# Reordering of the token-sum splits, one product copy, the head-sum rounding and the second head's low parts across the scalar and vector engine streams in the GLA phase

A Trainium2 kernel in raw Bass, reviewed for correctness before it was run.

## The reference

~~~python
import jax, jax.numpy as jnp
from jax import lax
import numpy as np
D_MODEL = 1024
BATCH = 1
SEQ = 512
DEPTH = 2
N_META = 16
EXPAND = 2
D_INNER = EXPAND * D_MODEL
N_A = DEPTH // 2
N_B = DEPTH - N_A
GLA_HEADS = 4
GLA_DK_TOTAL = D_INNER // 2
GLA_HEAD_K = GLA_DK_TOTAL // GLA_HEADS
GLA_HEAD_V = D_INNER // GLA_HEADS
GLA_GATE_RANK = 16
GLA_GATE_NORMALIZER = 16.0
GLA_CHUNK = 16
GLA_IN_COLS = 2 * GLA_DK_TOTAL + D_INNER + GLA_GATE_RANK + D_INNER
FOX_HEADS = 16
FOX_HEAD_DIM = D_INNER // FOX_HEADS
FOX_BLOCK = 128
FOX_IN_COLS = 2 * D_INNER
KV_COLS = 2 * D_INNER + FOX_HEADS
RMS_EPS = 1e-6
NEG_INF = -1e30
kernel_name = "gla_fox_yoco_meta_hybrid"
def rmsnorm(x, g):
    xf = x.astype(jnp.float32)
    y = xf * lax.rsqrt(jnp.mean(xf * xf, axis=-1, keepdims=True) + RMS_EPS)
    return (y * g.astype(jnp.float32)).astype(x.dtype)
def gla_chunked(q, k, v, log_a):
    B, L, H, dk = q.shape
    dv = v.shape[-1]
    n_chunks = L // GLA_CHUNK
    def to_chunks(t):
        return t.reshape(B, n_chunks, GLA_CHUNK, H, t.shape[-1]).transpose(1, 0, 3, 2, 4)
    qc, kc, vc, gc = to_chunks(q), to_chunks(k), to_chunks(v), to_chunks(log_a.astype(jnp.float32))
    causal = jnp.tril(jnp.ones((GLA_CHUNK, GLA_CHUNK), dtype=bool))
    def step(S, inp):
        qn, kn, vn, gn = inp
        b = jnp.cumsum(gn, axis=-2)
        b_last = b[..., -1:, :]
        q_dec = qn * jnp.exp(b)
        k_inv = kn * jnp.exp(-b)
        k_rem = kn * jnp.exp(b_last - b)
        attn = jnp.where(causal, jnp.einsum('bhik,bhjk->bhij', q_dec, k_inv), 0.0)
        o = jnp.einsum('bhij,bhjv->bhiv', attn, vn) + jnp.einsum('bhik,bhkv->bhiv', q_dec, S)
        S = jnp.exp(b_last[..., 0, :])[..., None] * S + jnp.einsum('bhjk,bhjv->bhkv', k_rem, vn)
        return S, o
    S0 = jnp.zeros((B, H, dk, dv), jnp.float32)
    _, o = lax.scan(step, S0, (qc, kc, vc, gc))
    return o.transpose(1, 0, 3, 2, 4).reshape(B, L, H, dv).astype(v.dtype)
def gla_layer(h, norm_g, w_in, w_gate_up, b_gate, head_norm_g, w_out):
    B, L, _ = h.shape
    proj = rmsnorm(h, norm_g) @ w_in
    o1 = GLA_DK_TOTAL
    o2 = 2 * GLA_DK_TOTAL
    o3 = o2 + D_INNER
    o4 = o3 + GLA_GATE_RANK
    q, k, v, g_low, r = jnp.split(proj, [o1, o2, o3, o4], axis=-1)
    log_a = jax.nn.log_sigmoid((g_low @ w_gate_up + b_gate).astype(jnp.float32)) / GLA_GATE_NORMALIZER
    q = q.reshape(B, L, GLA_HEADS, GLA_HEAD_K) * (GLA_HEAD_K ** -0.5)
    k = k.reshape(B, L, GLA_HEADS, GLA_HEAD_K)
    v = v.reshape(B, L, GLA_HEADS, GLA_HEAD_V)
    log_a = log_a.reshape(B, L, GLA_HEADS, GLA_HEAD_K)
    o = gla_chunked(q, k, v, log_a)
    o = rmsnorm(o, head_norm_g).reshape(B, L, D_INNER)
    return h + (o * jax.nn.silu(r)) @ w_out
def fox_shared_kv(h, kv_norm_g, w_kv, b_forget):
    B, L, _ = h.shape
    proj = rmsnorm(h, kv_norm_g) @ w_kv
    k, v, f_logit = jnp.split(proj, [D_INNER, 2 * D_INNER], axis=-1)
    k = k.reshape(B, L, FOX_HEADS, FOX_HEAD_DIM).transpose(0, 2, 1, 3)
    v = v.reshape(B, L, FOX_HEADS, FOX_HEAD_DIM).transpose(0, 2, 1, 3)
    log_f = jax.nn.log_sigmoid((f_logit + b_forget).astype(jnp.float32))
    cum = jnp.cumsum(log_f, axis=1).transpose(0, 2, 1)
    return k, v, cum
def fox_layer(h, norm_g, w_in, w_out, k, v, cum):
    B, L, _ = h.shape
    q, r = jnp.split(rmsnorm(h, norm_g) @ w_in, 2, axis=-1)
    q = q.reshape(B, L, FOX_HEADS, FOX_HEAD_DIM).transpose(0, 2, 1, 3) * (FOX_HEAD_DIM ** -0.5)
    bounds = [0, N_META] + list(range(N_META + FOX_BLOCK, L + 1, FOX_BLOCK))
    outs = []
    for start, end in zip(bounds[:-1], bounds[1:]):
        s = jnp.einsum('bhqd,bhkd->bhqk', q[:, :, start:end], k[:, :, :end]).astype(jnp.float32)
        s = s + cum[:, :, start:end, None] - cum[:, :, None, :end]
        causal = jnp.arange(start, end)[:, None] >= jnp.arange(end)[None, :]
        p = jax.nn.softmax(jnp.where(causal, s, NEG_INF), axis=-1)
        outs.append(jnp.einsum('bhqk,bhkd->bhqd', p.astype(v.dtype), v[:, :, :end]))
    o = jnp.concatenate(outs, axis=2).transpose(0, 2, 1, 3).reshape(B, L, D_INNER)
    return h + (o * jax.nn.silu(r)) @ w_out
def setup_inputs(seed: int = 0) -> dict:
    key = jax.random.key(seed)
    ks = jax.random.split(key, 16)
    f32 = jnp.float32
    nrm = lambda k, shape, scale: jax.random.normal(k, shape, f32) * scale
    return {
        "x": nrm(ks[0], (BATCH, SEQ, D_MODEL), 1.0),
        "meta_tokens": nrm(ks[1], (N_META, D_MODEL), 1.0),
        "norm_g": 1.0 + nrm(ks[2], (DEPTH, D_MODEL), 0.02),
        "gla_w_in": nrm(ks[3], (N_A, D_MODEL, GLA_IN_COLS), D_MODEL ** -0.5),
        "gla_w_gate_up": nrm(ks[4], (N_A, GLA_GATE_RANK, GLA_DK_TOTAL), GLA_GATE_RANK ** -0.5),
        "gla_b_gate": nrm(ks[5], (N_A, GLA_DK_TOTAL), 0.02),
        "gla_head_norm_g": 1.0 + nrm(ks[6], (N_A, GLA_HEAD_V), 0.02),
        "gla_w_out": nrm(ks[7], (N_A, D_INNER, D_MODEL), 0.5 * D_INNER ** -0.5),
        "kv_norm_g": 1.0 + nrm(ks[8], (D_MODEL,), 0.02),
        "fox_w_kv": nrm(ks[9], (D_MODEL, KV_COLS), D_MODEL ** -0.5),
        "fox_b_forget": nrm(ks[10], (FOX_HEADS,), 0.02),
        "fox_w_in": nrm(ks[11], (N_B, D_MODEL, FOX_IN_COLS), D_MODEL ** -0.5),
        "fox_w_out": nrm(ks[12], (N_B, D_INNER, D_MODEL), 0.5 * D_INNER ** -0.5),
        "final_norm_g": 1.0 + nrm(ks[13], (D_MODEL,), 0.02),
    }
def reference(x, meta_tokens, norm_g, gla_w_in, gla_w_gate_up, gla_b_gate, gla_head_norm_g,
              gla_w_out, kv_norm_g, fox_w_kv, fox_b_forget, fox_w_in, fox_w_out, final_norm_g):
    B = x.shape[0]
    meta = jnp.broadcast_to(meta_tokens[None].astype(x.dtype), (B, N_META, D_MODEL))
    h = jnp.concatenate([meta, x], axis=1)
    k_sh = v_sh = cum_sh = None
    for layer in range(DEPTH):
        if layer < N_A:
            h = gla_layer(h, norm_g[layer], gla_w_in[layer], gla_w_gate_up[layer], gla_b_gate[layer],
                          gla_head_norm_g[layer], gla_w_out[layer])
        else:
            if layer == N_A:
                k_sh, v_sh, cum_sh = fox_shared_kv(h, kv_norm_g, fox_w_kv, fox_b_forget)
            j = layer - N_A
            h = fox_layer(h, norm_g[layer], fox_w_in[j], fox_w_out[j], k_sh, v_sh, cum_sh)
    h = rmsnorm(h, final_norm_g)
    return h[:, N_META:]
_drawn_inputs = setup_inputs
def setup_inputs(seed=0):
    import zlib
    import numpy as np
    out = dict(_drawn_inputs(seed))
    spreads = {}
    factors = {'norm_g': 4.274,
     'gla_b_gate': 8.0,
     'gla_head_norm_g': 8.0,
     'kv_norm_g': 8.0,
     'fox_b_forget': 8.0,
     'final_norm_g': 2.746}
    for name, (base, spread) in spreads.items():
        noise = np.random.default_rng([zlib.crc32(name.encode()), seed]).standard_normal(out[name].shape)
        drawn = base * np.exp(spread * noise) if base else spread * noise
        out[name] = __import__('jax').numpy.asarray(drawn.astype(out[name].dtype))
    for name, factor in factors.items():
        out[name] = (out[name] * factor).astype(out[name].dtype)
    return out
~~~

## The kernel before

This version passed the check below.

Parts that the change does not touch are left out, as marked.

~~~python
import concourse.bass as bass
from concourse import mybir
from contextlib import ExitStack
F32 = mybir.dt.float32
F32R = mybir.dt.float32r
I32 = mybir.dt.int32
ALU = mybir.AluOpType
ACT = mybir.ActivationFunctionType
AX = mybir.AxisListType
P = 128
D_MODEL = 1024
D_INNER = 2 * D_MODEL
META = 16
SEQ = 512
T = META + SEQ
HALF = T // 2
KT = D_MODEL // P
BLK = 128
NBLK = SEQ // BLK
BANK = 512
CH = 1024
GLA_HEADS = 4
GLA_DK, GLA_DV = D_INNER // 2 // GLA_HEADS, D_INNER // GLA_HEADS
CT, VT = GLA_DK // P, GLA_DV // P
GLA_Q_SCALE = GLA_DK ** -0.5
GATE_NORM = 16.0
RANK = 16
FOX_HEADS = 16
FOX_Q_SCALE = (D_INNER // FOX_HEADS) ** -0.5
YT = D_INNER // P
EPS = 1e-6
LO_RING, HI_RING = 6, 4
AHEAD = 3
C_IDENT, C_BELOW, C_NEG, C_RESET = 0, 128, 256, 384
C_HEAD = C_RESET + T
C_ONES = C_HEAD + FOX_HEADS
C_ALL = C_ONES + P
G_NORM0, G_KV, G_NORM1, G_FIN, B_GATE, G_HEAD, B_F, V_ALL = 0, 8, 16, 24, 32, 40, 44, 45
OFF_W = [T - BLK * (j + 1) for j in range(NBLK)]
QJ_AT = [0, 400, 672, 816]
QJ_ALL = 832
SC_DIAG = [(6, 272), (5, 0), (6, 0), (7, 0)]
SC_OFF = [(4, 0), (5, 128), (6, 128), (7, 128)]
SC_LAST = (7, 144)
A_DIAG = [1072, 400, 800, 1200]
A_OFF = [0, 528, 928, 1328]
A_LAST = 1344
A_ALL = 1360
KEYS = [META + BLK * (b + 1) for b in range(NBLK)]
SUB_AT = [sum(KEYS[:b]) for b in range(NBLK)]
SUB_ALL = sum(KEYS)
PR_W = [BLK * (b + 2) for b in range(NBLK - 1)] + [T]
PT_AT = [(4, 0), (5, 0), (6, 0), (6, 288), (5, 416)]
PT_Q0 = [0, 96, 224, 352, 480]
AF_AT = [0, 512, 928, 1216, 1376]
AF_ALL = 1408
EXPS = ["qd", "kd", "q32", "k32", "q64", "k64", "kb", "qb", "eb", "qm", "km"]
DIFS = ["32", "64", "128", "end"]
MULS = ["q32", "q64", "qj3", "qj2", "qj1", "qj0", "qc2", "qc1", "qc0", "qm", "kd", "k32", "k64", "km"]
ROOTS = ["x", "h0", "h1", "h2", "h3", "x2"]
HS = SEQ // 2
VH = 4
S0, NS = 2, 15
PAIRS, QR = (3, 5), 6
SW = QR * P
WARM = 12
R_HI, R_MID, R_LO, R_ALL = 0, 32, 64, 64 + META
ROOT_AT, CUM_AT = 272, 432
FIRST_STRIPS = ["Q00", "Q01", "K00", "K01", "V00", "R00", "V01", "R01", "V02", "R02", "V03", "R03"]
GP = [(x, h) for h in range(1, GLA_HEADS) for x in "qkvrws"]
GP_STRIPS = {"q": ("Q", 0, 1), "k": ("K", 0, 1), "v": ("V", 1, 0), "r": ("R", 1, 0), "w": ("V", 3, 2), "s": ("R", 3, 2)}
GP_BANK = {1: 2, 6: 2, 7: 2, 2: 3, 5: 0, 3: 0, 4: 1}
GP_ORDER = []
# ... lines 74 to 76 left out
GP_AT = {x: i + 1 for i, x in enumerate(GP_ORDER)}
T_AT = {0: 1, 2: 2, 1: 3, 3: 4}
GP_OUT, GP_OUT_W = ("11", "22", "21", "12"), ("22", "21", "11", "12")
# ... lines 80 to 117 left out
JOBS = (["LOW"] + [j for h in range(GLA_HEADS) for j in gla_jobs(h)] + [f"W{d}" for d in range(KT)]
        + ["LOWF", "m0", "k0", "u0", "k1", "q0"] + [j for h in range(FOX_HEADS) for j in fox_step(h)] + ["w0", "w1", "w2", f"w{KT - 1}"])
JOB = {j: n for n, j in enumerate(JOBS)}
PLACE, BEFORE = {}, {}
# ... lines 122 to 149 left out
CHUNKS = (FIRST_STRIPS + [c for n in range(len(GP)) for c in pair_chunks(n)] + [f"W{d}{half}" for d in range(KT) for half in "ab"]
# ... lines 151 to 153 left out
CHUNK = {c: n for n, c in enumerate(CHUNKS)}
def loaded(c):
    return c[0] != "e" and not (c[0] == "s" and c[2] in "456") and not (c[0] == "p" and c[3] == "e")
LOADED = [c for c in CHUNKS if loaded(c)]
AT = {c: n for n, c in enumerate(LOADED)}
LOADS = [sum(loaded(CHUNKS[m]) for m in range(n % LO_RING, n + 1, LO_RING)) for n in range(len(CHUNKS))]
PRODUCTS = (1, 5, 2, 6, 7, 4, 3)
def made(h, product):
    return len(GP_ORDER) + len(PRODUCTS) * (h - S0) + PRODUCTS.index(product) + 1
OUTPUTS = ("11", "n5", "m", "22", "21", "12")
def output(h, name):
    return len(GP_OUT) * len(GP) + len(OUTPUTS) * (h - S0) + OUTPUTS.index(name) + 1
TAIL = ("7", "n1", "4", "n", "1", "m1", "2", "m", "5", "6", "3")
def tail_made(p, name):
    return len(GP_ORDER) + len(PRODUCTS) * (NS - S0) + len(TAIL) * p + TAIL.index(name) + 1
TAIL_OUT = ("4", "n", "2", "m", "1", "5", "u2", "u3", "21")
# ... lines 170 to 177 left out
def program(nc, xT, consts, vecs, w_low, w_up, w_all, w_f, out, rows_out):
    with ExitStack() as c:
        def sb(name, shape, dt=F32, on=c):
            return on.enter_context(nc.sbuf_tensor(name, shape, dt))
        def sem(name):
            return c.enter_context(nc.semaphore(name))
        psum = c.enter_context(nc.psum_tensor("psum", [P, 8 * BANK], F32))
# ... lines 185 to 212 left out
        zeros = sb("zeros", [P, P])
        th = sb("th", [P, 3, KT // 2, HALF], F32R)
        u3 = sb("u3", [P, HALF])
        with ExitStack() as one:
# ... lines 217 to 299 left out
        GP_X = {1: (part_of(xh, 0, 0), part_of(xl, 0, 0)), 2: (part_of(xh, 1, 0), part_of(xl, 1, 0)), 3: (part_of(xh, 1, 1), part_of(xl, 1, 1)),
                5: (th[:, 0], part_of(tl, 0, 0)), 6: (th[:, 1], part_of(tl, 0, 1)), 7: (th[:, 2], part_of(tl, 1, 0)),
                4: (part_of(xh, 0, 1), part_of(tl, 1, 1))}
        def four(ap):
# ... lines 304 to 358 left out
        TURNED = (PLACE["w2"], 6)
# ... lines 360 to 364 left out
        SPREAD, SUMMED = PLACE[f"w{KT - 1}"], (4, 5)
# ... lines 366 to 371 left out
        h_keep = nc.dram_tensor("h_keep", (P, KT, SEQ), F32, kind="Internal").ap()
        y_keep = nc.dram_tensor("y_keep", (NS - 1, P, SEQ), F32, kind="Internal").ap()
        sums = nc.dram_tensor("sums", (FOX_HEADS, T), F32, kind="Internal").ap()
# ... lines 375 to 486 left out
        def _(sp):
# ... lines 488 to 562 left out
            back = CHUNK[f"e{NS - 1}"] + LO_RING + 1
            keep = {CHUNK[f"W{d + 1}b"] + LO_RING: d for d in range(1, KT - 1)}
            keep.update({CHUNK["W1b"] + LO_RING: 0, CHUNK["k0"] + LO_RING: KT - 1})
            for n in range(4, len(CHUNKS)):
                if n in spread:
                    spread_sums(spread[n])
                if n == CHUNK["W2b"]:
                    sp.wait_ge(prod_done, len(GP_ORDER))
                    for d in range(KT):
                        sp.dma_start(hT[:, d, :], xT[:, d, :]).then_inc(h_loaded[d], 16)
                if n in keep:
                    d = keep[n]
                    sp.wait_ge(h_made, d + 1)
                    sp.dma_start(h_keep[:, d, :], hT[:, d, META:T]).then_inc(h_kept, 16)
# ... lines 577 to 680 left out
        def _(act):
# ... lines 682 to 851 left out
                    act.wait_ge(out_made, gp_out_at(pair("r" if v < 2 else "s", h), "12" if v % 2 else "21"))
                nc.scalar.activation(gsr[:, v % 2, :], gsr[:, v % 2, :], ACT.Silu).then_inc(silu_made, 1)
            def gla_square(h, v):
                done(act, f"A{h}{v}")
                if v >= 2:
                    act.wait_ge(hacc_made, 3 * h + v - 1)
                elif h:
                    act.wait_ge(hacc_made, 3 * h)
                    act.wait_ge(rstd_made, h + 1)
                else:
                    act.wait_ge(rstd_made, 1)
                nc.scalar.activation(sq[:, v % 2, :], joined(slot(f"A{h}{v}")), ACT.Square).then_inc(hsq_made, 1)
            def gla_scores_hi(h):
                act.wait_ge(score_done, h + 1)
                if h:
                    done(act, f"A{h - 1}3")
                nc.scalar.activation(g_hi[:, 0:400], bank(4, 0, 400), ACT.Copy).then_inc(ghi_made, 1)
                act.wait_ge(masked, 3 * h + 1)
                nc.scalar.activation(g_hi[:, 400:800], bank(5, 0, 400), ACT.Copy).then_inc(ghi_made, 1)
                act.wait_ge(masked, 3 * h + 2)
                nc.scalar.activation(g_hi[:, 800:1200], bank(6, 0, 400), ACT.Copy).then_inc(ghi_made, 1)
                act.wait_ge(masked, 3 * h + 3)
                nc.scalar.activation(g_hi[:, 1200:1344], bank(7, 0, 144), ACT.Copy).then_inc(ghi_made, 1)
                if h == 0:
                    act.wait_ge(stack_zeroed, 2)
                nc.scalar.activation(g_hi[R_LO:R_ALL, A_LAST:A_ALL], bank(7, 144, 160, 0, META), ACT.Copy)
                nc.scalar.activation(g_hi[R_HI:META, A_LAST:A_ALL], bank(7, 144, 160, 0, META), ACT.Copy).then_inc(ghi_made, 1)
            def head_sum_hi(h):
                act.wait_ge(hacc_made, 3 * h + 3)
                nc.scalar.activation(sum_parts[:, 0, :], acc[:], ACT.Copy).then_inc(sum_hi, 1)
            def y_high(h):
                act.wait_ge(score_done, GLA_HEADS)
                for i in range(4 * h, 4 * h + 4):
                    act.wait_ge(yn_made, i + 1)
                    nc.scalar.activation(y_hi[:, i, :], y[:, i, :], ACT.Copy).then_inc(yhi_made, 1)
            def keep(n, i):
                act.wait_ge(prod_done, GP_AT[((1, 6, 7)[i], n)])
                if n:
                    act.wait_ge(out_made, gp_out_at(n - 1, ("11", "12", "21")[i]))
                nc.scalar.activation((u1, u2, u3[:])[i], bank(GP_BANK[1], 0, HALF), ACT.Copy, scale=(1.0, 1.0, -1.0)[i]).then_inc(copied, 1)
            def s1_high(n):
                if n == len(GP):
                    return
                act.wait_ge(s1_sum, 16 * (n + 1))
                if n:
                    act.wait_ge(prod_done, GP_AT[(5, n - 1)])
                else:
                    done(act, "R03")
                nc.scalar.activation(gs1_hi, two(gs1(n)[0]), ACT.Copy).then_inc(s1hi_made, 1)
            def pair_high(n, x):
                split(CHUNK[f"p{n:02d}{x}"] if n < len(GP) else CHUNK["W0a" if x == "a" else "W0b"])
            def second_high(n):
                m = CHUNK[f"p{n:02d}e"]
                act.wait_ge(s2_sum, 16 * (n + 1))
                wait_chunk_used(act, m - HI_RING)
                nc.scalar.activation(w_hi[:, m % HI_RING, 0:CH // 2], raw[:, m % LO_RING, 0:CH // 2], ACT.Copy).then_inc(s1hi_made, 1)
            def token_sums_high(n):
                act.wait_ge(xn_made, KT + T_AT[n])
                if n == 3:
                    nc.scalar.activation(part_of(xh, 0, 1), sums_raw[3], ACT.Copy).then_inc(xh_made, 1)
                else:
                    nc.scalar.activation(th[:, n], sums_raw[n], ACT.Copy).then_inc(xh_made, 1)
            def tokens_high(k, t):
                nc.scalar.activation(part_of(xh, k, t), part_of(hT, k, t), ACT.Copy).then_inc(xh_made, 1)
            for h in range(GLA_HEADS):
                if h == 0:
                    ahead("Q01")
                    gate_abs(0, 0)
                    ahead("K00")
                    gate_abs(0, 1)
                    ahead("K01")
                    gate_exp(0)
                    gate_log(0)
                    gla_value(0, 0)
                    ahead("V00")
                    decays(0)
                    ahead("R00")
                    gla_values_hi(0, 0)
                    ahead("V01")
                    gla_value(0, 1)
                    ahead("R01")
                    gla_gate(0, 0)
                    gla_gate(0, 1)
                    gla_scores_hi(0)
                    ahead("V02")
                    gla_value(0, 2)
                    gate_abs(1, 0)
                    gate_abs(1, 1)
                    gate_exp(1)
                    gla_square(0, 0)
                    gla_values_hi(0, 1)
                    gate_log(1)
                    split(CHUNK["p00a"])
                    token_sums_high(0)
                    token_sums_high(2)
                    token_sums_high(1)
                    gla_gate(0, 2)
                    gla_square(0, 1)
                    gla_values_hi(0, 2)
                    gla_value(0, 3)
                    second_high(0)
                    act.wait_ge(xn_made, KT)
                    done(act, "R03")
                    tokens_high(0, 0)
                    gla_square(0, 2)
                    gla_values_hi(0, 3)
                    tokens_high(1, 0)
                    act.wait_ge(ones_loaded, 16)
                    nc.scalar.activation(ones_r[:], ones, ACT.Copy).then_inc(set_hi, 1)
                    s1_high(0)
                    gla_gate(0, 3)
                    tokens_high(1, 1)
                    token_sums_high(3)
                    continue
                else:
                    n = pair("q", h)
                    if h > 1:
                        gla_gate(h - 1, 2)
                    if h > 1:
                        second_high(n)
                    keep(n, 0)
                    pair_high(n, "b")
                    if h > 1:
                        gla_gate(h - 1, 3)
                    keep(n, 1)
                    pair_high(n, "e")
                    pair_high(n + 1, "a")
                    gla_square(h - 1, 3)
                    s1_high(n + 1)
                    head_sum_hi(h - 1)
                    keep(n, 2)
                    decay_qd(h)
                    decay_kd(h)
                    n = pair("k", h)
                    second_high(n)
                    keep(n, 0)
                    pair_high(n, "b")
                    decay_32(h)
                    keep(n, 1)
                    pair_high(n, "e")
                    pair_high(n + 1, "a")
                    s1_high(n + 1)
                    decay_64(h)
                    keep(n, 2)
                    n = pair("v", h)
                    second_high(n)
                    keep(n, 0)
                    pair_high(n, "b")
                    decay_kb(h)
                    decay_qb(h)
                    keep(n, 1)
                    pair_high(n, "e")
                    pair_high(n + 1, "a")
                    s1_high(n + 1)
                    decays_last(h)
                    keep(n, 2)
                    root(f"h{h - 1}", GLA_DV)
                    n = pair("r", h)
                    second_high(n)
                    keep(n, 0)
                    pair_high(n, "b")
                    keep(n, 1)
                    pair_high(n, "e")
                    pair_high(n + 1, "a")
                    s1_high(n + 1)
                    gla_values_hi(h, 0)
                    keep(n, 2)
                    gla_gate(h, 0)
                n = pair("w", h)
                second_high(n)
                keep(n, 0)
                gla_scores_hi(h)
                gla_gate(h, 1)
                pair_high(n, "b")
                pair_high(n, "e")
                pair_high(n + 1, "a")
                keep(n, 1)
                s1_high(n + 1)
                if h + 1 < GLA_HEADS:
                    gate_abs(h + 1, 0)
                keep(n, 2)
                if h + 1 < GLA_HEADS:
                    gate_abs(h + 1, 1)
                if h + 1 < GLA_HEADS:
                    gate_exp(h + 1)
                else:
                    y_high(0)
                n = pair("s", h)
                gla_square(h, 0)
                gla_values_hi(h, 1)
                second_high(n)
                keep(n, 0)
                if h + 1 < GLA_HEADS:
                    gate_log(h + 1)
                pair_high(n, "b")
                pair_high(n, "e")
                pair_high(n + 1, "a")
                if h + 1 == GLA_HEADS:
                    y_high(1)
                gla_square(h, 1)
                gla_values_hi(h, 2)
                keep(n, 1)
                s1_high(n + 1)
                gla_square(h, 2)
                keep(n, 2)
                gla_values_hi(h, 3)
            split(CHUNK["W0b"])
            gla_gate(3, 2)
            gla_gate(3, 3)
            y_high(2)
            gla_square(3, 3)
            head_sum_hi(3)
            split(CHUNK["W1a"])
            root("h3", GLA_DV)
            ahead("W0a")
            ahead("W0b")
            y_high(3)
            for d in range(KT):
                if d:
                    ahead(f"W{d}a")
# ... lines 1072 to 1082 left out
            H = FOX_HEADS
            U_ORDER = (3, 2, 0, 1)
# ... lines 1085 to 1342 left out
        def _(dve):
# ... lines 1344 to 1572 left out
            def last_head_norm():
# ... lines 1574 to 1576 left out
                for i in (4 * h, 4 * h + 2):
                    nc.vector.tensor_tensor(y[:, i:i + 2, :], y[:, i:i + 2, :], acc[:].rearrange("p (a n) -> p a n", a=1).to_broadcast([P, 2, T]),
                                            ALU.mult).then_inc(yn_made, 2)
            def y_low(h):
                for i in range(4 * h, 4 * h + 4):
                    dve.wait_ge(yhi_made, i + 1)
# ... lines 1583 to 1625 left out
                to = (a if name[0] == "1" else b)[:, c:c + HALF]
                tt(to, u, bank(GP_BANK[product], 0, HALF), ALU.subtract if name == "22" else ALU.add, out_made)
            def tokens_low(k, t, n):
                dve.wait_ge(xh_made, KT + n)
                tt(part_of(xl, k, t), part_of(hT, k, t), part_of(xh, k, t).bitcast(F32), ALU.subtract, xl_made)
            def token_sums_low(c, k, t, hi, n, used):
                dve.wait_ge(xh_made, KT + n)
                if used:
                    dve.wait_ge(xl_made, KT + used)
                dve.wait_ge(xn_made, KT + 4)
                tt(part_of(tl, k, t), sums_raw[c], hi.bitcast(F32), ALU.subtract, xl_made)
            def norm_tokens(k):
                dve.wait_ge(xl_made, k + 1)
                dve.wait_ge(squared, k + 1)
                nc.vector.scalar_tensor_tensor(hT[:, k, :], hT[:, k, :], vec[:, G_NORM0 + k:G_NORM0 + k + 1], rstd[:], op0=ALU.mult, op1=ALU.mult).then_inc(xn_made, 1)
            def token_sum(c):
                b11, b12, b21, b22 = (part_of(hT, k, t) for k in range(2) for t in range(2))
                if c == 0:
                    dve.wait_ge(xn_made, KT)
                    dve.wait_ge(glow_lo, 1)
                    dve.wait_ge(up_stacked, 16 * 3)
                    tt(sums_raw[0], b11, b12, ALU.subtract, xn_made)
                elif c == 2:
                    tt(sums_raw[2], b22, b12, ALU.subtract, xn_made)
                elif c == 1:
                    dve.wait_ge(xn_made, KT + 2)
                    nc.vector.scalar_tensor_tensor(sums_raw[1], sums_raw[2], -1.0, b11, op0=ALU.mult, op1=ALU.subtract).then_inc(xn_made, 1)
                else:
                    dve.wait_ge(xn_made, KT + 3)
                    tt(sums_raw[3], sums_raw[1], b21, ALU.add, xn_made)
            def head_row(h, i):
                dve.wait_ge(rstd_made, h + 2)
                dve.wait_ge(y_made, 4 * h + 4)
                i += 4 * h
                tt(y[:, i, :], y[:, i, :], acc[:], ALU.mult, yn_made)
            for h in range(GLA_HEADS):
                if h == 0:
                    gla_query(0, 0)
                    dve.wait_ge(glow_hi, 1)
                    dve.wait_ge(glow_summed, 4)
                    tt(g_stack[R_MID:R_MID + RANK, :], glow, g_stack[R_HI:R_HI + RANK, :].bitcast(F32), ALU.subtract, glow_lo)
                    gla_query(0, 1)
                    gate_min(0, 0)
                    ahead("Q01")
                    gate_min(0, 1)
                    gla_key(0, 0)
                    ahead("K00")
                    nc.vector.memset(gv_hi[0:R_ALL, NBLK, :].bitcast(F32), 0.0).then_inc(stack_zeroed, 1)
                    nc.vector.memset(g_hi[0:R_ALL, A_LAST:A_ALL].bitcast(F32), 0.0).then_inc(stack_zeroed, 1)
                    dve.wait_ge(cst_loaded, 16)
                    gla_key(0, 1)
                    ahead("K01")
                    gate_logs(0)
                    gate_sum(0, 0)
                    gate_sum(0, 1)
                    difs_first(0)
                    difs_second(0)
                    ahead("V00")
                    difs_third(0)
                    difs_last(0)
                    gla_gate(0, 0)
                    mul_qd(0)
                    mul_q32(0)
                    mul_q64(0)
                    mul_qj(0)
                    mul_qc(0)
                    muls_far(0)
                    gla_values_lo(0, 0)
                    muls_k(0)
                    ahead("R00")
                    ahead("V01")
                    ahead("R01")
                    gla_gate(0, 1)
                    done(dve, "LOW")
                    dve.wait_ge(rstd_made, 1)
                    for k in range(KT // 2):
                        norm_tokens(k)
                    gla_mask(0)
                    gla_scores_lo(0)
                    ahead("V02")
                    for k in range(KT // 2, KT - 1):
                        norm_tokens(k)
                    gate_min(1, 0)
                    norm_tokens(KT - 1)
                    gate_min(1, 1)
                    token_sum(0)
                    token_sum(2)
                    token_sum(1)
                    gla_out(0, 0)
                    gla_values_lo(0, 1)
                    token_sum(3)
                    gla_gate(0, 2)
                    token_sums_low(1, 0, 1, th[:, 1], 3, 0)
                    gate_logs(1)
                    gla_out(0, 1)
                    gla_values_lo(0, 2)
                    head_add(0, 1)
                    first_low(0)
                    pair_low(0, "a")
                    gate_sum(1, 0)
                    gate_sum(1, 1)
                    done(dve, "R03")
                    tokens_low(0, 0, 4)
                    gla_gate(0, 3)
                    tokens_low(1, 0, 5)
                    gla_out(0, 2)
                    gla_values_lo(0, 3)
                    head_add(0, 2)
                    continue
                else:
                    n = pair("q", h)
                    second_low(n)
                    if h == 1:
                        s1_low(n)
                    if h == 1:
                        token_sums_low(0, 0, 0, th[:, 0], 1, 2)
                        token_sums_low(2, 1, 0, th[:, 2], 2, 3)
                    else:
                        pair_out(n - 1, "12")
                        gla_out(h - 1, 2)
                        head_add(h - 1, 2)
                    pair_low(n, "b")
                    if h == 1:
                        tokens_low(1, 1, 6)
                        token_sums_low(3, 1, 1, part_of(xh, 0, 1), 7, 6)
                    pair_out(n, "11")
                    pair_low(n, "e")
                    first_low(n + 1)
                    gla_out(h - 1, 3)
                    head_add(h - 1, 3)
                    if h == 1:
                        difs_first(h)
                        difs_second(h)
                    pair_out(n, "22")
                    pair_out(n, "21")
                    head_sum_lo(h - 1)
                    pair_low(n + 1, "a")
                    s1_low(n + 1)
                    n = pair("k", h)
                    second_low(n)
                    pair_out(n - 1, "12")
                    pair_low(n, "b")
                    pair_out(n, "11")
                    difs_third(h)
                    mul_qd(h)
                    mul_q32(h)
                    pair_low(n, "e")
                    first_low(n + 1)
                    pair_out(n, "22")
                    pair_out(n, "21")
                    pair_low(n + 1, "a")
                    s1_low(n + 1)
                    difs_last(h)
                    n = pair("v", h)
                    second_low(n)
                    pair_out(n - 1, "12")
                    pair_low(n, "b")
                    pair_out(n, "11")
                    mul_q64(h)
                    pair_low(n, "e")
                    first_low(n + 1)
                    pair_out(n, "22")
                    pair_out(n, "21")
                    pair_low(n + 1, "a")
                    s1_low(n + 1)
                    mul_qj(h)
                    n = pair("r", h)
                    second_low(n)
                    pair_out(n - 1, "12")
                    pair_low(n, "b")
                    pair_out(n, "11")
                    mul_qc(h)
                    muls_far(h)
                    muls_k(h)
                    gla_values_lo(h, 0)
                    half_inverse(h - 1, 0)
                    pair_low(n, "e")
                    first_low(n + 1)
                    pair_out(n, "22")
                    pair_out(n, "21")
                    pair_low(n + 1, "a")
                    s1_low(n + 1)
                n = pair("w", h)
                second_low(n)
                gla_mask(h)
                pair_out(n - 1, "12")
                gla_scores_lo(h)
                pair_low(n, "b")
                half_inverse(h - 1, 1)
                if h + 1 < GLA_HEADS:
                    gate_min(h + 1, 0)
                pair_low(n, "e")
                first_low(n + 1)
                pair_out(n, "22")
                if h + 1 < GLA_HEADS:
                    gate_min(h + 1, 1)
                pair_out(n, "21")
                pair_out(n, "11")
                if h:
                    head_row(h - 1, 0)
                    head_row(h - 1, 1)
                pair_low(n + 1, "a")
                s1_low(n + 1)
                n = pair("s", h)
                second_low(n)
                gla_out(h, 0)
                gla_values_lo(h, 1)
                pair_out(n - 1, "12")
                if h + 1 == GLA_HEADS:
                    y_low(0)
                if h + 1 == GLA_HEADS:
                    y_low(1)
                else:
                    gate_logs(h + 1)
                    gate_sum(h + 1, 0)
                if h:
                    head_row(h - 1, 2)
                    head_row(h - 1, 3)
                gla_out(h, 1)
                gla_values_lo(h, 2)
                head_add(h, 1)
                pair_out(n, "11")
                pair_low(n, "b")
                pair_low(n, "e")
                first_low(n + 1)
                if h + 1 < GLA_HEADS:
                    gate_sum(h + 1, 1)
                    difs_first(h + 1)
                    difs_second(h + 1)
                pair_out(n, "22")
                pair_out(n, "21")
                gla_values_lo(h, 3)
                pair_low(n + 1, "a")
                s1_low(n + 1)
            split(CHUNK["W0b"])
            pair_out(len(GP) - 1, "12")
            gla_out(3, 2)
            head_add(3, 2)
            y_low(2)
            gla_out(3, 3)
            head_add(3, 3)
            head_sum_lo(3)
            split(CHUNK["W1a"])
            inverse("h3", acc[:])
            ahead("W0a")
            ahead("W0b")
            last_head_norm()
            y_low(3)
            dve.wait_ge(f_loaded, 16)
            tt(f_w[:], f_raw[:], vec[:, G_KV:G_KV + KT].rearrange("p (k n) -> p k n", n=1).to_broadcast([P, KT, RANK]), ALU.mult, low_made)
            for d in range(KT):
                if 0 < d < KT - 1:
                    ahead(f"W{d}a")
                done(dve, f"W{d}")
                dve.wait_ge(h_loaded[d], 32)
                tt(two(hT[:, d, :]), halves(slot(f"W{d}")), two(hT[:, d, :]), ALU.add, h_made)
                dve.wait_ge(sq_made, d + 1)
                if d == 1:
                    dve.wait_ge(sums_done, 5)
                    tt(acc[:], sq[:, 0, :], sq[:, 1, :], ALU.add, acc_made)
                elif d > 1:
                    dve.wait_ge(acc_made, d - 1)
                    tt(acc[:], acc[:], sq[:, d % 2, :], ALU.add, acc_made)
                dve.wait_ge(zh_made, d + 1)
                dve.wait_ge(h_made, d + 1)
                nc.vector.scalar_tensor_tensor(zl[:, d, :], hT[:, d, :], vec[:, G_KV + d:G_KV + d + 1], zh[:, d, :].bitcast(F32),
                                               op0=ALU.mult, op1=ALU.subtract).then_inc(zl_made, 1)
                if 0 < d < KT - 1:
                    ahead(f"W{d}b")
            dve.wait_ge(h_made, KT)
            dve.wait_ge(low_made, 2)
            tt(z_end[:], hT[:, :, SEQ:T], vec[:, G_KV:G_KV + KT].rearrange("p (k n) -> p k n", n=1).to_broadcast([P, KT, META]), ALU.mult, z_end_made)
            H = FOX_HEADS
            U_ORDER = (3, 2, 0, 1)
            nc.vector.memset(fv_end[0:R_ALL, :].bitcast(F32), 0.0).then_inc(stack_zeroed, 1)
            nc.vector.memset(a_hi[0:R_ALL, AF_AT[NBLK]:AF_ALL].bitcast(F32), 0.0).then_inc(stack_zeroed, 1)
            x = slot("LOWF")
            dve.wait_ge(f_copied, 1)
            tt(two(fb), halves(x, H), two(f_a), ALU.add, f_sum)
            done(dve, "m0")
            split_to("u00")
            for n, part in enumerate((f_t, f_u)):
                dve.wait_ge(f_copied, n + 2)
                dve.wait_ge(f_sum, n + 1)
                tt(fb, fb, part, ALU.add, f_sum)
            inverse("x2", rstd[:])
            def fox_key(h):
                done(dve, f"k{h}")
                if h:
                    dve.wait_ge(khi_made, h)
                    dve.wait_ge(klo_made, h)
                    if strassen(h - 1):
                        dve.wait_ge(qhi_made, h)
                        dve.wait_ge(qlo_made, h)
                nc.vector.scalar_tensor_tensor(two(fkf[:]), halves(slot(f"k{h}")), -FOX_Q_SCALE if strassen(h) else FOX_Q_SCALE, two(rstd[:]),
                                               op0=ALU.mult, op1=ALU.mult).then_inc(kf_made, 1)
            def keys_lo(h):
                dve.wait_ge(khi_made, h + 1)
                dve.wait_ge(kf_made, h + 1)
                tt(fk_lo[:], fkf[:], fk_hi[:].bitcast(F32), ALU.subtract, klo_made)
            def queries_lo(h):
                dve.wait_ge(qhi_made, h + 1)
                tt(fq_lo[:], bank(slot(f"q{h}")), fq_hi[:].bitcast(F32), ALU.subtract, qlo_made)
            def summed_queries_lo(h):
                dve.wait_ge(qhi_made, h + 1)
                dve.wait_ge(out_made, output(h, "21"))
                tt(fq_lo[:], fkf[:, 0:SEQ], fq_hi[:].bitcast(F32), ALU.subtract, qlo_made)
            def weight_sums(h):
                i = h - S0
                r, q, e = (CHUNK[f"{x}{h}"] for x in "rqe")
                w11, w12 = raw[:, r % LO_RING, 0:CH // 2], raw[:, r % LO_RING, CH // 2:CH]
                w21, w22 = raw[:, q % LO_RING, 0:CH // 2], raw[:, q % LO_RING, CH // 2:CH]
                for n in (r, q):
                    dve.wait_ge(w_loaded[n % LO_RING], 16 * LOADS[n])
                if i:
                    dve.wait_ge(prod_done, made(h - 1, 5))
                nc.vector.tensor_tensor(s1_raw[:], w21, w22, ALU.add).then_inc(sum_made, 1)
                dve.wait_ge(sum_made, 4 * i + 1)
                nc.vector.tensor_tensor(w21, w21, w11, ALU.add).then_inc(sum_made, 1)
            def first_sums(h):
                dve.wait_ge(prod_done, made(h, 6))
                dve.wait_ge(copied, 3 * len(GP) + h - S0 + 1)
# ... lines 1948 to 2359 left out
        def _(pe):
# ... lines 2361 to 2415 left out
            PARTS = ((0, 0), (0, 1), (1, 0))
# ... lines 2417 to 2737 left out
            S_AT = [(7, 272), (7, 0), (6, 0), (4, 0)]
# ... lines 2739 to 2786 left out
            H = FOX_HEADS
# ... lines 2788 to 2967 left out
def kernel(x, meta_tokens, norm_g, gla_w_in, gla_w_gate_up, gla_b_gate, gla_head_norm_g, gla_w_out, kv_norm_g,
# ... lines 2969 to 3037 left out
    aps = [nc.dram_tensor(k, v.shape, F32, kind="ExternalInput").ap() for k, v in ins.items()]
    out = nc.dram_tensor("outT", (P, KT, HS), F32, kind="ExternalOutput").ap()
    rows_out = nc.dram_tensor("rows_out", (HS, D_MODEL), F32, kind="ExternalOutput").ap()
# ... lines 3041 to 3045 left out
~~~

## The change

The change reorders work that is already synchronised by semaphores so that the first fast-product operands are ready sooner. The scalar engine rounds the three token sums right after `gate_exp(1)`, and the vector engine forms the low part of sum 1 right after `gla_out(0, 0)`. `keep(n, 2)` goes ahead of `head_sum_hi`, so the product bank is freed earlier. `y_low(1)` moves behind the last pair outputs, to a place where the vector engine has slack.

~~~diff
--- before.py
+++ after.py
@@ -937,15 +937,15 @@
                     gla_value(0, 2)
                     gate_abs(1, 0)
                     gate_abs(1, 1)
                     gate_exp(1)
+                    token_sums_high(0)
+                    token_sums_high(2)
+                    token_sums_high(1)
                     gla_square(0, 0)
                     gla_values_hi(0, 1)
                     gate_log(1)
                     split(CHUNK["p00a"])
-                    token_sums_high(0)
-                    token_sums_high(2)
-                    token_sums_high(1)
                     gla_gate(0, 2)
                     gla_square(0, 1)
                     gla_values_hi(0, 2)
                     gla_value(0, 3)
@@ -977,10 +977,10 @@
                     pair_high(n, "e")
                     pair_high(n + 1, "a")
                     gla_square(h - 1, 3)
                     s1_high(n + 1)
+                    keep(n, 2)
                     head_sum_hi(h - 1)
-                    keep(n, 2)
                     decay_qd(h)
                     decay_kd(h)
                     n = pair("k", h)
                     second_high(n)
@@ -1711,12 +1711,12 @@
                     token_sum(0)
                     token_sum(2)
                     token_sum(1)
                     gla_out(0, 0)
+                    token_sums_low(1, 0, 1, th[:, 1], 3, 0)
                     gla_values_lo(0, 1)
                     token_sum(3)
                     gla_gate(0, 2)
-                    token_sums_low(1, 0, 1, th[:, 1], 3, 0)
                     gate_logs(1)
                     gla_out(0, 1)
                     gla_values_lo(0, 2)
                     head_add(0, 1)
@@ -1832,11 +1832,9 @@
                 gla_values_lo(h, 1)
                 pair_out(n - 1, "12")
                 if h + 1 == GLA_HEADS:
                     y_low(0)
-                if h + 1 == GLA_HEADS:
-                    y_low(1)
-                else:
+                if h + 1 < GLA_HEADS:
                     gate_logs(h + 1)
                     gate_sum(h + 1, 0)
                 if h:
                     head_row(h - 1, 2)
@@ -1854,8 +1852,10 @@
                     difs_second(h + 1)
                 pair_out(n, "22")
                 pair_out(n, "21")
                 gla_values_lo(h, 3)
+                if h + 1 == GLA_HEADS:
+                    y_low(1)
                 pair_low(n + 1, "a")
                 s1_low(n + 1)
             split(CHUNK["W0b"])
             pair_out(len(GP) - 1, "12")
~~~

## The check

The check is the build for the chip, then a run in the instruction-level simulator with its race detector on. The run must end, and the outputs must be finite and agree with the reference within bounds. The ways it can end:

A. it passes
B. a data race: two accesses to the same memory (SBUF, PSUM or DRAM) that nothing orders, a PSUM bank conflict among them
C. a semaphore race: a wait that different increments can meet, or an increment or clear that is not ordered with a wait and can change what the wait sees
D. deadlock or hang: instructions wait on each other for ever, whether the build finds the cycle, the simulator stops, or the run times out
E. NaN or inf turns up in an output or on the way
F. wrong values: finite, but they differ from the reference by more than the check allows
G. a read of memory that was never written or still holds another tile's data, or an access out of bounds
H. the build refuses the kernel: no space, an operand or instruction that the hardware rules do not allow, or a check of the builder such as low-precision accumulation
I. the chip stops the program with an error

## The review, before the run

The change adds and removes no instruction. Among the risks are therefore a wait that now sits before its producer on the same engine, and a buffer whose protection came from program order.

**Vector engine, `xn_made`.** The visible increments are these. `norm_tokens(k)` adds 1 for each of KT = 8 tiles, giving 8. `token_sum(0)`, `(2)`, `(1)` and `(3)` add 1 each, giving 9, 10, 11 and 12. `T_AT = {0: 1, 2: 2, 1: 3, 3: 4}` fixes the same numbering. The inner waits agree: `token_sum(1)` waits for `KT + 2` and `token_sum(3)` for `KT + 3`.

`token_sums_low` contains an unconditional `dve.wait_ge(xn_made, KT + 4)`, which is 12. Only `token_sum(3)` can bring the count to 12.

In the old order `token_sum(3)` stood before `token_sums_low(1, 0, 1, th[:, 1], 3, 0)`. In the new order the vector stream is:
- `token_sum(0)`, `token_sum(2)`, `token_sum(1)`: the count is 11.
- `gla_out(0, 0)`: it follows all of the norms, and nothing here suggests that it touches `xn_made`.
- `token_sums_low(1, 0, 1, th[:, 1], 3, 0)`: it waits for 12.
- `gla_values_lo(0, 1)`, then `token_sum(3)`: this would make 12, but it is behind the wait in the same in-order stream.

The first wait in the helper, `xh_made >= KT + 3`, is met by the three scalar copies. `used` is 0, so the `xl_made` wait is skipped. The third wait can never be met.

A hidden increment elsewhere would be the only escape. It would make the exact counts in `token_sum(1)`, `token_sum(3)` and `token_sums_high` wrong in the version that passed. The data itself needs only `sums_raw[1]`, which is ready at `KT + 3`. The helper nevertheless asks for all four sums, and the change does not touch the helper.

The other engines then stop too. On the scalar engine `token_sums_high(3)` waits for `KT + T_AT[3]`, also 12. Later vector work, such as `gla_values_lo(0, 1)`, never issues, so its consumers starve.

**Scalar engine, `token_sums_high` moved up.** Its waits are for 9, 10 and 11, and all three producers stand before the stuck wait. Those producers need the norms, `glow_lo` and `up_stacked`. The vector work ahead of them needs `gla_scores_hi(0)` and `gate_abs(1, ·)`, which the scalar engine still issues earlier. There is no cycle here. The order 0, 2, 1 is kept, so the `xh_made` numbers KT+1 to KT+3 keep their meaning. `th` is a separate allocation, and its visible consumers wait on later counts.

**`keep(n, 2)` before `head_sum_hi(h - 1)`.** `keep` waits on `prod_done` for product 7 and on the previous pair's `"21"` output. Neither comes after `head_sum_lo(h - 1)` in the vector stream. The order of the `copied` increments is unchanged, because `head_sum_hi` increments `sum_hi`. Safe.

**`y_low(1)` delayed.** The order of `y_low` 0, 1, 2, 3 is kept, so its counts keep their meaning. It waits on `yhi_made` 5 to 8, which `y_high(1)` makes on the scalar engine. The vector work skipped over does not visibly depend on it. The buffers behind the low parts are in omitted lines, so a little doubt remains, but execution does not get this far.

**Shapes, dtypes, numerics.** Every call keeps its operands, and no arithmetic changes. An earlier write to `th` could in principle meet an unseen alias, but no shown line suggests one.

The least trustworthy place is the moved `token_sums_low(1, 0, 1, th[:, 1], 3, 0)`, which is ahead of `token_sum(3)`. Keeping the call after `token_sum(3)` would repair it. Relaxing the wait to `KT + 3` for that call would need proof that its slice of `tl` does not overlap anything that `token_sum(3)` still reads.

Chances: A 2%, B 2%, C 1%, D 93%, E 0.5%, F 0.5%, G 0.5%, H 0.3%, I 0.2%.

Forecast: D

## The result

The version deadlocked.

~~~text
DeadlockException: Deadlock detected!
simulate(): machine quiescent with 13 timeline(s) still parked — deadlock:
  core 0 I-100: parked on SemWait { wait: SyncWait { sync_type: semaphore, id: 126, ant_name: Some("job_done"), wait_mode: sem_ge_imm, wait_value: Some(22), wait_reg: None }, receive_overhead_ns: 0 }
  core 0 I-1277: parked on SemWait { wait: SyncWait { sync_type: semaphore, id: 149, ant_name: Some("strip_made"), wait_mode: sem_ge_imm, wait_value: Some(7), wait_reg: None }, receive_overhead_ns: 8 }
  core 0 I-1279: parked on DeviceAcquire { device: Engine { engine: Activation, component: WAIT_STAGE }, role: OTHER, parts: DeviceParts { mask: 65535, mode: 0 } }
  core 0 I-3342: parked on SemWait { wait: SyncWait { sync_type: semaphore, id: 161, ant_name: Some("xn_made"), wait_mode: sem_ge_imm, wait_value: Some(12), wait_reg: None }, receive_overhead_ns: 7 }
  core 0 I-3344: parked on DeviceAcquire { device: Engine { engine: DVE, component: WAIT_STAGE }, role: OTHER, parts: DeviceParts { mask: 65535, mode: 0 } }
  core 0 I-3345: parked on DeviceAcquire { device: Engine { engine: DVE, component: WAIT_STAGE }, role: OTHER, parts: DeviceParts { mask: 65535, mode: 0 } }
  core 0 I-3346: parked on DeviceAcquire { device: Engine { engine: DVE, component: WAIT_STAGE }, role: OTHER, parts: DeviceParts { mask: 65535, mode: 0 } }
  core 0 I-3347: parked on DeviceAcquire { device: Engine { engine: DVE, component: WAIT_STAGE }, role: OTHER, parts: DeviceParts { mask: 65535, mode: 0 } }
  core 0 I-3348: parked on DeviceAcquire { device: Engine { engine: DVE, component: WAIT_STAGE }, role: OTHER, parts: DeviceParts { mask: 65535, mode: 0 } }
  core 0 I-3350: parked on DeviceAcquire { device: Engine { engine: DVE, component: WAIT_STAGE }, role: OTHER, parts: DeviceParts { mask: 65535, mode: 0 } }
  core 0 I-3352: parked on DeviceAcquire { device: Engine { engine: DVE, component: WAIT_STAGE }, role: OTHER, parts: DeviceParts { mask: 65535, mode: 0 } }
  core 0 I-714: parked on SemWait { wait: SyncWait { sync_type: semaphore, id: 154, ant_name: Some("s1_loaded"), wait_mode: sem_ge_imm, wait_value: Some(32), wait_reg: None }, receive_overhead_ns: 8 }
  core 0 I-7215: parked on SemWait { wait: SyncWait { sync_type: semaphore, id: 153, ant_name: Some("vlo_made"), wait_mode: sem_ge_imm, wait_value: Some(2), wait_reg: None }, receive_overhead_ns: 12 }
  Core 0: DVE waits for an instruction of its own.
[cut]
~~~

## The repair

A later version passed the same check. Against the failing version:

~~~diff
--- before.py
+++ after.py
@@ -1626,19 +1626,19 @@
                 to = (a if name[0] == "1" else b)[:, c:c + HALF]
                 tt(to, u, bank(GP_BANK[product], 0, HALF), ALU.subtract if name == "22" else ALU.add, out_made)
             def tokens_low(k, t, n):
                 dve.wait_ge(xh_made, KT + n)
                 tt(part_of(xl, k, t), part_of(hT, k, t), part_of(xh, k, t).bitcast(F32), ALU.subtract, xl_made)
             def token_sums_low(c, k, t, hi, n, used):
                 dve.wait_ge(xh_made, KT + n)
                 if used:
                     dve.wait_ge(xl_made, KT + used)
-                dve.wait_ge(xn_made, KT + 4)
+                dve.wait_ge(xn_made, KT + (3 if c == 1 else 4))
                 tt(part_of(tl, k, t), sums_raw[c], hi.bitcast(F32), ALU.subtract, xl_made)
             def norm_tokens(k):
                 dve.wait_ge(xl_made, k + 1)
                 dve.wait_ge(squared, k + 1)
                 nc.vector.scalar_tensor_tensor(hT[:, k, :], hT[:, k, :], vec[:, G_NORM0 + k:G_NORM0 + k + 1], rstd[:], op0=ALU.mult, op1=ALU.mult).then_inc(xn_made, 1)
             def token_sum(c):
                 b11, b12, b21, b22 = (part_of(hT, k, t) for k in range(2) for t in range(2))
                 if c == 0:
                     dve.wait_ge(xn_made, KT)
~~~

## Why

The fault is one move on the vector engine combined with a helper that the move left unchanged. `token_sums_low` contains, for every call, `dve.wait_ge(xn_made, KT + 4)`. With KT = 8 this is a wait for 12.

In the lines shown, `xn_made` is raised only by vector instructions. The eight `norm_tokens(k)` calls bring it to 8. Then `token_sum(0)`, `token_sum(2)` and `token_sum(1)` bring it to 9, 10 and 11, and `token_sum(3)` makes 12. The table `T_AT = {0: 1, 2: 2, 1: 3, 3: 4}` gives the same numbers.

The code order on the vector engine after the change is:
1. `token_sum(0)`, `token_sum(2)`, `token_sum(1)`, after which the count is 11.
2. `gla_out(0, 0)`.
3. `token_sums_low(1, 0, 1, th[:, 1], 3, 0)`, the waiter, which asks for 12.
4. `gla_values_lo(0, 1)`.
5. `token_sum(3)`, the holder, which would make 12.

The waiter stands before the holder in one in-order stream, so the increment can never issue. Before the change, the call stood after `token_sum(3)` and `gla_gate(0, 2)`, and the same wait was met.

The tool message matches. I-3342 is parked on `xn_made` with `wait_value: Some(12)`. Seven further instructions are parked on the DVE wait stage behind it. The closing line says "DVE waits for an instruction of its own." The other parked waits are consistent with starvation. One of them waits for `vlo_made` to reach 2, which fits `gla_values_lo(0, 1)` being the second such call and lying behind the waiter. The line that raises `vlo_made` is left out, so that link is an inference.

The repair changes the wait to `dve.wait_ge(xn_made, KT + (3 if c == 1 else 4))`. For the moved call `c` is 1, so the wait becomes 11. The third sum, made by `token_sum(1)`, precedes the call and brings the count to exactly 11, so the cycle is gone.

This is a cure. The instruction reads `sums_raw[1]`, whose writer is `token_sum(1)`, and 11 is the count that writer produces. The other operand, `th[:, 1]`, is covered by `dve.wait_ge(xh_made, KT + n)` with n = 3. The repaired version passed with the race detector on, so that run found nothing against writing the `tl` slice before `token_sum(3)`.

The repair is that one line. The remaining moves are still in place in the version that passed: the earlier `token_sums_high` calls, `keep(n, 2)` ahead of `head_sum_hi(h - 1)`, and the later `y_low(1)`. None of them caused the failure. Moving the call back behind `token_sum(3)`, with those other moves kept, should also remove the cycle; this was not run.

The evidence does not settle whether calls with `c` of 0 and 2 need 12, because the layout of `tl` and `sums_raw` is left out. It also does not settle which source lines the waits on `job_done`, `strip_made` and `s1_loaded` belong to.

## On a chip

It would hang on a chip too: the Trainium skill's page "TensorE: Matmul & The Clock Gate" describes the vector engine's queue as strict FIFO, so the increment behind the unmet wait could not overtake it. The skill's page "Debugging Trainium Hangs" lists an unsatisfiable semaphore wait among the causes of a hang, and the run would end in the execution timeout. The harm therefore does not depend on the checker, though no chip run is shown.

## The review in hindsight

The forecast and the cause were both right. The deciding step was opening the body of the moved helper, finding that "`token_sums_low` contains an unconditional `dve.wait_ge(xn_made, KT + 4)`, which is 12", and counting the stream in its new order to 11. The review also noticed that the data needs only the count `KT + 3`, which is the value the repair uses.

One detail about the knock-on stops needs a qualification. "The other engines then stop too. On the scalar engine `token_sums_high(3)` waits for `KT + T_AT[3]`, also 12" is true of the code, but it is not the place where the scalar engine halted. The tool lists all 13 parked timelines, and the only wait on `xn_made` is the one with DVE instructions queued behind it. The Activation engine appears to be stuck elsewhere: its I-1279 is parked on the wait stage, and I-1277, close to it in number, waits on `strip_made`. `token_sums_high(3)` is late in the scalar stream, after `gla_square(0, 1)` and others that seem to depend on stalled work, and no parked wait shows that it was reached.

The caution about `tl` overlapping something that `token_sum(3)` reads was reasonable with the layout left out; the passing repair closed it.

## What to carry to other kernels

When a call moves earlier in an engine's stream, open its body and compare each wait value with the increments issued before the new position. A wait that was harmless because its producer came earlier in the same stream becomes a deadlock once the call crosses that producer, if no other increment can meet the wait. A helper shared by several calls may wait for the strictest case. If one call moves, work out the count that its operands need, check also who still uses the memory it writes, and run the race check on the weaker wait; a clean run is evidence, not proof.
